# A change to a kernel

A Trainium2 kernel in raw Bass. Each change is traced through the code before it is run; then its result is given, and at the end why.

## The inputs

From the reference program:

~~~python
D_MODEL = 1024
BATCH = 1
SEQ = 1024
DEPTH = 1
DEC_BATCH = 8
DEC_SEQ = 4
PAST_LEN = 8192
PAGE_SIZE = 128
D_MIX = D_MODEL
D_ATTN = D_MIX // 2
D_CONV = D_MIX - D_ATTN
HEAD_DIM = 64
N_HEADS = D_ATTN // HEAD_DIM
N_KV_HEADS = 2
GROUP = N_HEADS // N_KV_HEADS
KV_DIM = N_KV_HEADS * HEAD_DIM
WINDOW = 128
ATTN_BLOCK = WINDOW
WIN_BUF = min(WINDOW, PAST_LEN)
CONV_W = 3
IN_SPLITS = (D_ATTN, D_ATTN + KV_DIM, D_ATTN + 2 * KV_DIM,
             D_ATTN + 2 * KV_DIM + D_CONV, D_ATTN + 2 * KV_DIM + 2 * D_CONV)
IN_COLS = D_ATTN + 2 * KV_DIM + 3 * D_CONV
N_ADA = 6
PEER_HEADS = 8
N_KEYS = 128
N_EXPERTS = N_KEYS * N_KEYS
PEER_TOPK = 16
D_KEY = 256
D_HALF = D_KEY // 2
PEER_BLOCK = 256
EPS = 1e-6
NEG_INF = -1e30
kernel_name = 'hymba_conv_swa_peer_step'
_drawn_inputs = setup_inputs
def setup_inputs(seed: int = 0) -> dict:
    key = jax.random.key(seed)
    ks = jax.random.split(key, 20)
    def nrm(k, shape, scale):
        return jax.random.normal(k, shape, jnp.float32) * scale
    return {
        'x_prompt': nrm(ks[0], (BATCH, SEQ, D_MODEL), 1.0),
        'x_sample': nrm(ks[1], (DEC_BATCH, DEC_SEQ, D_MODEL), 1.0),
        'c_prompt': nrm(ks[2], (BATCH, D_MODEL), 1.0),
        'c_sample': nrm(ks[3], (DEC_BATCH, D_MODEL), 1.0),
        'cache_k': nrm(ks[4], (DEPTH, DEC_BATCH, WIN_BUF, N_KV_HEADS, HEAD_DIM), 1.0),
        'cache_v': nrm(ks[5], (DEPTH, DEC_BATCH, WIN_BUF, N_KV_HEADS, HEAD_DIM), 1.0),
        'state_conv': nrm(ks[6], (DEPTH, DEC_BATCH, CONV_W - 1, D_CONV), 1.0),
        'norm_mix_g': 1.0 + nrm(ks[7], (DEPTH, D_MODEL), 0.05),
        'norm_ffn_g': 1.0 + nrm(ks[8], (DEPTH, D_MODEL), 0.05),
        'w_ada': nrm(ks[9], (DEPTH, D_MODEL, N_ADA * D_MODEL), 0.5 * D_MODEL ** -0.5),
        'b_ada': nrm(ks[10], (DEPTH, N_ADA * D_MODEL), 0.01),
        'w_in': nrm(ks[11], (DEPTH, D_MODEL, IN_COLS), D_MODEL ** -0.5),
        'conv_w': nrm(ks[12], (DEPTH, CONV_W, D_CONV), CONV_W ** -0.5),
        'attn_sinks': nrm(ks[13], (DEPTH, N_HEADS), 1.0),
        'w_out': nrm(ks[14], (DEPTH, D_MIX, D_MODEL), D_MIX ** -0.5),
        'peer_wq': nrm(ks[15], (DEPTH, D_MODEL, PEER_HEADS * D_KEY), D_MODEL ** -0.5),
        'peer_keys': nrm(ks[16], (DEPTH, PEER_HEADS, 2, N_KEYS, D_HALF), D_HALF ** -0.5),
        'peer_u': nrm(ks[17], (DEPTH, N_EXPERTS, D_MODEL), D_MODEL ** -0.5),
        'peer_v': nrm(ks[18], (DEPTH, N_EXPERTS, D_MODEL), 1.0),
        'norm_final_g': 1.0 + nrm(ks[19], (D_MODEL,), 0.05),
    }
def setup_inputs(seed=0):
    import zlib
    import numpy as np
    out = dict(_drawn_inputs(seed))
    spreads = {}
    factors = {'attn_sinks': 4.31}
    for name, (base, spread) in spreads.items():
        noise = np.random.default_rng([zlib.crc32(name.encode()), seed]).standard_normal(out[name].shape)
        drawn = base * np.exp(spread * noise) if base else spread * noise
        out[name] = jnp.asarray(drawn.astype(out[name].dtype))
    for name, factor in factors.items():
        out[name] = (out[name] * factor).astype(out[name].dtype)
    return out
~~~

## The kernel

This version passes the check below. Parts that the changes do not touch are left out, as marked.

~~~python
from contextlib import ExitStack
import numpy as np
import concourse.bass as bass
from concourse import mybir
D = 1024
KT = D // 128
SEQ, NS, TS = 1024, 8, 4
NSAMP = NS * TS
T = SEQ + NSAMP
PT = SEQ // 128
TT = PT + 1
AHEAD = 3
DH, NH, NKV = 64, 8, 2
GRP = NH // NKV
WIN = 128
DC = 512
CT = DC // 128
INC = 512 + 256 + 3 * DC
NADA = 6
PH, NK, TOPK = 8, 128, 16
CAND = TOPK * TOPK
GT = 32
GROUPS = T // GT
HU = PH // 2
UNITS = 2 * GROUPS
EPS = 1e-6
NEG = -1e30
LOW = -3.0e38
RING = 8
UB = 2
NU = TOPK // UB
UBUFS = RING // UB
VB = 4
NV = TOPK // VB
VBUFS = RING // VB
# ... lines 36 to 38 left out
ALU = mybir.AluOpType
ACT = mybir.ActivationFunctionType
AX = mybir.AxisListType
def rows_of(t):
    return 128 if t < PT else NSAMP
ORDER = [0, 1, 2, 3, 4, 5] + [base + c for c in range(CT) for base in (6, 10, 14)]
LATER = PT - AHEAD
FIRST = 8 * AHEAD
CA = AHEAD * 128
NA = CA + NSAMP
NB = LATER * 128
HALF = ((0, 384), (384, NB))
EARLY = list(range(AHEAD)) + [PT]
NORMED = EARLY + list(range(AHEAD, PT))
BATCH = (slice(0, len(EARLY)), slice(len(EARLY), TT))
BESIDE = [("VN", 0), ("KN", 0), ("CK", 0), ("S", 0), ("S", 1), ("SA", 0), ("SB", 0), ("P", 0), ("P", 1), ("V", 0), ("S", 2), ("SC", 0),
          ("S", 3), ("SD", 0), ("P", 2), ("SA", 1), ("SB", 1), ("P", 3), ("V", 1), ("S", 4), ("SC", 1), ("S", 5), ("SD", 1), ("P", 4),
          ("P", 5), ("V", 2)]
AFTER = [("UT", 0), ("K", 0), ("K", 1), ("K", 2)]
def woven():
    parts = [("T", AHEAD - 1)] + [("X", t) for t in range(AHEAD, PT)] + [("Q", h) for h in range(PH)] + [("W", q) for q in range(4)]
    parts += [("I", 2 * pos + half) for pos in range(len(ORDER)) for half in range(2)] + [("VN", 1), ("KN", 1), ("UT", 1)]
    for blk in range(AHEAD, PT):
        n = 2 * blk
        parts += [("S", n), ("P", n - 1), ("V", blk - 1), ("S", n + 1), ("P", n)] if blk > AHEAD else [("S", n), ("S", n + 1), ("P", n)]
    parts += [("P", 2 * PT - 1), ("V", PT - 1)]
    for t in range(AHEAD, TT):
        parts += [("H0", t), ("H1", t)]
        if t > AHEAD:
            parts.append(("T", t - 1))
    return parts + [("T", TT - 1)]
WOVEN = woven()
PIECES = BESIDE + AFTER + WOVEN
AT = {piece: i for i, piece in enumerate(PIECES)}
EV = [sum(kind != "H0" for kind, _ in PIECES[:i]) for i in range(len(PIECES) + 1)]
BESIDE_AT = {(6 + q // 2, q % 2): [i for i in range(len(BESIDE)) if i * 24 // len(BESIDE) == q] for q in range(24)}
WB = len(BESIDE) + len(AFTER)
LOAD = {"T": 2, "X": 2, "Q": 7, "W": 2, "VN": 1, "KN": 1, "UT": 1, "S": 2, "P": 2, "V": 2, "H0": 7, "H1": 7}
FIT, MOST = 9, (1, 3, 2, 1)
# ... lines 78 to 92 left out
GAPS = gaps()
def gap(n, q):
    return GAPS[n][q] if 0 <= n < len(GAPS) else []
def build(nc, a, out):
    ctx = ExitStack()
    with ctx:
        def sb(name, shape, dt=f32):
            return ctx.enter_context(nc.sbuf_tensor(name, shape, dt))
        def sem(name):
            return ctx.enter_context(nc.semaphore(name))
        mod_d = nc.dram_tensor("mod_d", (1 + NS, NADA * D), f32, kind="Internal").ap()
        x1_d = nc.dram_tensor("x1_d", (T, D), f32, kind="Internal").ap()
        h2T_d = nc.dram_tensor("h2T_d", (PT, 128, D), f32, kind="Internal").ap()
        sc_d = nc.dram_tensor("sc_d", (FIRST, 128, 2 * NK), f32, kind="Internal").ap()
        arena = sb("arena", [128, 51360])
        def R(off, *shape, p=128):
            n = int(np.prod(shape))
            v = arena[0:p, off:off + n]
            if len(shape) == 2:
                v = v.rearrange("p (a b) -> p a b", a=shape[0])
            if len(shape) == 3:
                v = v.rearrange("p (a b c) -> p a b c", a=shape[0], b=shape[1])
            return v
# ... lines 116 to 139 left out
        S = [R(47264 + 1024 * i, GRP, 256) for i in range(2)]
# ... lines 141 to 175 left out
        ident, sel = sb("ident", [128, 128]), sb("sel", [128, NSAMP])
# ... lines 177 to 208 left out
        PS = ctx.enter_context(nc.psum_tensor("PS", [128, 8, 512], f32))
# ... lines 210 to 234 left out
        def x_rows(t):
            return a["x_prompt"][t * 128:(t + 1) * 128, :] if t < PT else a["x_sample"]
        def x1_rows(t):
            return x1_d[t * 128:t * 128 + rows_of(t), :]
        def in_cols(ct):
            return [(ct * 64, 64), (256 + ct * 64, 64)] if ct < 4 else [(ct * 128, 128)]
        def evA(pos):
            return sum(ORDER[i] < 14 for i in range(pos + 1))
        def evD(pos):
            return sum(ORDER[i] >= 14 for i in range(pos + 1))
        def win_count(pos):
            return 16 * sum(len(in_cols(ORDER[i])) for i in range(pos % 4, pos + 1, 4))
        def ada_buf(i):
            return i if i < 8 else i % 4
        def ada_load(i):
            return 16 * sum(ada_buf(j) == ada_buf(i) for j in range(i + 1))
        def take(sem_of, count):
            return sem_of[count % 3], 16 * (count // 3 + 1)
        @block.sync
        def _(sp):
# ... lines 255 to 259 left out
            def load_wada(i):
                if i >= 8:
                    sp.wait_ge(s["pe_mod"], max(j for j in range(i) if ada_buf(j) == ada_buf(i)) + 1)
                sp.dma_start(wada[ada_buf(i)], wv[i % 8, :, (i // 8) * 2048:(i // 8 + 1) * 2048]).then_inc(wada_ld[ada_buf(i)], 16)
            def load_win(pos):
                if pos >= 4:
                    sp.wait_ge(s["pe_p2"], pos - 3)
                n = 0
                for c0, w in in_cols(ORDER[pos]):
                    sp.dma_start(win[pos % 4][:, :, n:n + w], wv2[:, :, c0:c0 + w]).then_inc(win_ld[pos % 4], 16)
                    n += w
            def load_sample_bias(kv):
                sp.dma_start(biasS, a["alibi_s"][:, kv, :].rearrange("p (n c) -> p n c", n=NS)).then_inc(s["biasS_ld"], 16)
# ... lines 273 to 313 left out
            def load_scores(m):
                sp.wait_ge(s["idx_ready"], m - 1)
                if m >= 8:
                    q = (m - 8) // 4
                    sp.wait_ge(sc2_st[q % 2], 16 * (q // 2 + 1))
                sp.dma_start(scb[m % 2], sc_d[m, :, :].rearrange("p (a b) -> p a b", a=2)).then_inc(sc_ld[m % 2], 16)
            def load_h2T(t):
                sp.wait_ge(s["h2r_ev"], 4 * (t - 1))
                sp.wait_ge(h2T_st[t % 2], 16 * (t // 2))
                sp.dma_start(h2T[t % 2], h2T_d[t, :, :].rearrange("p (k c) -> p k c", k=KT)).then_inc(h2T_ld[t % 2], 16)
            def load_x1(t):
                sp.dma_start(x2b[0:rows_of(t), :], x1_rows(t)).then_inc(s["x1_ld"], 16)
            def put_out(f):
                sp.wait_ge(s["y_out"], f + 1)
                dst = out["y_prompt"][f * 128:(f + 1) * 128, :] if f < PT else out["y_sample"]
                sp.dma_start(dst, x2b[0:rows_of(f), :]).then_inc(s["out_st"], 16)
                if f + 1 < TT:
                    sp.wait_ge(s["out_st"], 16 * (f + 1))
                    sp.wait_ge(x1_st[(f + 1) % 2], 16 * ((f + 1) // 2 + 1))
                    load_x1(f + 1)
# ... lines 334 to 366 left out
            for j in range(TS):
                sp.dma_start(g2s[j:NSAMP:TS, :], mod_d[1:9, 5 * D:6 * D]).then_inc(s["g2s_ld"], 16)
            for f in range(2, TT):
                if f + 2 < PT:
# ... lines 371 to 378 left out
        def _(po):
# ... lines 380 to 404 left out
            def conv(acc, tap, src, gate, c):
                nonlocal seq
                po.tensor_scalar(acc, src(0), cw[:, 0, c:c + 1], None, ALU.mult).then_inc(s["conv_step"], 1)
                for j in (1, 2):
                    po.tensor_scalar(tap, src(j), cw[:, j, c:c + 1], None, ALU.mult).then_inc(s["conv_step"], 1)
                    po.wait_ge(s["conv_step"], seq + 2 * j)
                    po.tensor_tensor(acc, acc, tap, ALU.add).then_inc(s["conv_step"], 1)
                    po.wait_ge(s["conv_step"], seq + 2 * j + 1)
                po.tensor_tensor(gate, gate, acc, ALU.mult).then_inc(s["conv_step"], 1)
                seq += 6
                po.wait_ge(s["conv_step"], seq)
            def tiles(v):
                return v.rearrange("p (t c) -> p t c", c=128)
            def prompt_conv(c, lo, hi):
                conv(tiles(cg[c % 2][:, lo:hi]), tiles(tap[:, lo:hi]), lambda j: tiles(uP[:, c, j + lo:j + hi]), zall[:, lo // 128:hi // 128, 4 + c, :], c)
# ... lines 420 to 435 left out
            def gather_u(m, b):
                if b == 0:
                    po.wait_ge(s["idx_ready"], m + 1)
                if m * NU + b >= UBUFS:
                    po.wait_ge(s["dots_done"], m * NU + b + 1 - UBUFS)
                for k in range(b * UB, (b + 1) * UB):
                    po.indirect_dma_start(
                        out=Ur[:, k % RING, :], out_offset=None, in_=a["peer_u"],
                        in_offset=bass.IndirectOffsetOnAxis(ap=eid[m % 4][:, k:k + 1], axis=0),
                    ).then_inc(u_ld[b % UBUFS], 16)
            def gather_v(m, b):
                if m == 0 and b == 0:
                    po.wait_ge(s["pe_o"], AHEAD)
                if m * NV + b >= VBUFS:
                    po.wait_ge(s["pv_done"], m * NV + b + 1 - VBUFS)
                for k in range(b * VB, (b + 1) * VB):
                    po.indirect_dma_start(
                        out=Vr[:, k % RING, :], out_offset=None, in_=a["peer_v"],
                        in_offset=bass.IndirectOffsetOnAxis(ap=eid[m % 4][:, k:k + 1], axis=0),
                    ).then_inc(v_ld[b % VBUFS], 16)
            def gather_last(q):
                po.wait_ge(s["dots_done"], (UNITS - 1) * NU + 6 + 2 * q)
                for k in range(q * VB, (q + 1) * VB):
                    po.indirect_dma_start(
                        out=Ur[:, k % RING, :], out_offset=None, in_=a["peer_v"],
                        in_offset=bass.IndirectOffsetOnAxis(ap=eid[(UNITS - 1) % 4][:, k:k + 1], axis=0),
                    ).then_inc(last_ld[q], 16)
# ... lines 463 to 476 left out
            for q in (2, 3):
                po.wait_ge(s["pv_done"], (UNITS - 2) * NV + q + 1)
                for k in range(q * VB, (q + 1) * VB):
                    po.indirect_dma_start(
                        out=Vr[:, k % RING, :], out_offset=None, in_=a["peer_v"],
                        in_offset=bass.IndirectOffsetOnAxis(ap=eid[(UNITS - 1) % 4][:, k:k + 1], axis=0),
                    ).then_inc(v_ld[q % VBUFS], 16)
        @block.tensor
        def _(pe):
            mm = pe.matmul
            pe.wait_ge(s["const_ld"], 16 * NCONST)
            for k in range(KT):
                last = pe.transpose(PS[:, 0, k * 9:(k + 1) * 9], crow[:, k * 128:(k + 1) * 128], ident[0:9, 0:9])
            last = pe.transpose(PS[:, 0, 72:72 + 3 * CT], cwn[:, :], ident[0:3 * CT, 0:3 * CT])
            last.then_inc(s["ct_ps"], 1)
            pe.wait_ge(s["ct_done"], 1)
            def modulate(i):
                k, bank = i % 8, (1, 4, 5)[i // 8]
                pe.wait_ge(wada_ld[ada_buf(i)], ada_load(i))
                for j in range(4):
                    last = mm(PS[32 * j:32 * j + 9, bank, :], cT[:, k, :], wada[ada_buf(i)][:, j * 512:(j + 1) * 512], start=k == 0, stop=k == KT - 1)
                last.then_inc(s["pe_mod"], 1)
            def turn(e):
                t = EARLY[e]
                r, b = rows_of(t), 4 + 2 * (e % 2)
                pe.wait_ge(s["h_done"], e + 1)
                if e >= 2:
                    pe.wait_ge(s["hT_ev"], e - 1)
                for k in range(KT):
                    last = pe.transpose(PS[:, b + k // 4, (k % 4) * r:(k % 4 + 1) * r], xt[t][:, k * 128:(k + 1) * 128], ident[0:r, 0:r])
                last.then_inc(s["pe_hT"], 1)
            def piece(i):
                kind, n = PIECES[i]
                pe.wait_ge(s["piece_ev"], EV[i])
                if kind == "VN":
# ... lines 512 to 514 left out
                    for t in range(count):
                        last = pe.transpose(PS[:, 6 + t // 4, (t % 4) * 128:(t % 4 + 1) * 128], src[:, t * 128:(t + 1) * 128], ident[:, :])
                if kind == "KN" and n:
                    last = pe.transpose(PS[:, 6, 0:128], kT[:, SEQ - 128:SEQ], ident[:, :])
                if kind == "KN" and n == 0:
                    pe.transpose(PS[0:NSAMP, 6, 0:128], vT[:, CA:NA], ident[:, :])
                    pe.transpose(PS[0:NSAMP, 6, 128:256], kT[:, SEQ:T], ident[:, :])
                    pe.wait_ge(s["state_ld"], 16)
                    for c in range(CT):
                        last = pe.transpose(PS[:, 7, c * 16:(c + 1) * 16], stn[:, c * 128:(c + 1) * 128], ident[0:16, 0:16])
                if kind == "CK":
                    pe.wait_ge(s["cache_ld"], 32)
                    for m in range(NS):
                        last = pe.transpose(PS[:, 6 + m // 4, (m % 4) * 128:(m % 4 + 1) * 128], cKn[:, m, :], ident[:, :])
                if kind == "S":
                    blk, p = n // 2, n % 2 * 64
                    lo = 128 if blk == 0 else 0
                    for h in range(GRP):
                        last = mm(PS[:, 6 + h // 2, (h % 2) * 256 + lo:(h % 2 + 1) * 256], zq[blk][p:p + 64, h, :],
                                  kT[p:p + 64, (blk - 1) * 128 + lo:(blk + 1) * 128], start=True, stop=True)
                if kind == "P":
                    pe.wait_ge(s["p_done"], n + 1)
                    for half in ((1,) if n < 2 else (0, 1)):
                        for h in range(GRP):
                            last = pe.transpose(PS[:, 6 + half, h * 128:(h + 1) * 128], S[n % 2][:, h, half * 128:(half + 1) * 128], ident[:, :])
                if kind == "V":
                    for kv in range(NKV):
                        p = kv * 64
                        for half in ((1,) if n == 0 else (0, 1)):
                            last = mm(PS[p:p + 64, 6, :], vnat[:, n - 1 + half, p:p + 64], PTb[kv][:, half, :],
                                      start=half == (1 if n == 0 else 0), stop=half == 1)
                if kind == "SA":
                    p = n * 64
                    pe.wait_ge(s["q16_done"], 1)
                    for m in range(NS):
                        last = mm(PS[0:16, 6 + m // 4, (m % 4) * 128:(m % 4 + 1) * 128], q16[p:p + 64, m, :], cKT[p:p + 64, m, :], start=True, stop=True)
                if kind == "SB":
                    p = n * 64
                    for m in range(NS):
                        last = mm(PS[0:16, 6, m * 32:(m + 1) * 32], q16[p:p + 64, m, :], kT[p:p + 64, SEQ:T], start=True, stop=True)
                if kind == "SC":
                    pe.wait_ge(s["sp_done"], n + 1)
                    for m in range(NS):
                        pe.transpose(PS[:, 6, m * 16:(m + 1) * 16], SS[:, m, 0:128], ident[0:16, 0:16])
                        last = pe.transpose(PS[0:NSAMP, 7, m * 16:(m + 1) * 16], SS[:, m, 128:160], ident[0:16, 0:16])
                if kind == "SD":
                    p = n * 64
                    mm(PS[p:p + 64, 6, 0:NS * 16], vnat[0:NSAMP, PT, p:p + 64], PTn.rearrange("p n c -> p (n c)"), start=True, stop=False)
                    for m in range(NS):
                        last = mm(PS[p:p + 64, 6, m * 16:(m + 1) * 16], cVn[:, m, p:p + 64], PTc[:, m, :], start=False, stop=m == NS - 1)
                if kind == "UT" and n == 0:
                    pe.wait_ge(s["utail_done"], 1)
                    for c in range(CT):
                        last = pe.transpose(PS[0:16, 7, c * 128:(c + 1) * 128], utail[:, c, :], ident[:, :])
                if kind == "UT" and n:
                    for c in range(CT):
                        last = pe.transpose(PS[0:2, 6, c * 128:(c + 1) * 128], uB[:, c, NB:NB + 2], ident[:, :])
                if kind == "X":
                    pe.wait_ge(s["h_done"], len(EARLY) + n - AHEAD + 1)
                    for k in range(KT):
                        last = pe.transpose(PS[:, 6 + k // 4, (k % 4) * 128:(k % 4 + 1) * 128], xt[n][:, k * 128:(k + 1) * 128], ident[:, :])
                if kind == "Q":
                    pe.wait_ge(*take(wqA_ld, PH - 3 + n))
                    for half in range(2):
                        for t in (1, 2):
                            for k in range(KT):
                                last = mm(PS[:, 6 + n % 2, half * 256 + (t - 1) * 128:half * 256 + t * 128],
                                          wqA[(PH - 3 + n) % 3][:, k, half * 128:(half + 1) * 128], (h2T[1] if t == 1 else h2T2)[:, k, :],
                                          start=k == 0, stop=k == KT - 1)
                if kind == "W":
                    for m in range(4 * n, 4 * n + 4):
                        col, u, at = m // 2 * GT, m % 2, m % 2 * 256
                        for j in range(HU):
                            h = HU * u + j
                            for half in range(2):
                                last = mm(PS[j * GT:(j + 1) * GT, 6 + m % 4 // 2, at + half * 128:at + (half + 1) * 128],
                                          qA12[:, 2 * h + half, col:col + GT], keysT[:, 2 * h + half, :], start=True, stop=True)
                if kind == "I":
                    pos, half = n // 2, n % 2
# ... lines 594 to 596 left out
                    for k in range(KT):
                        last = mm(PS[:, 6 + half, 0:hi - lo], winB[pos % 3][:, k, :], hTB[:, k, lo:hi], start=k == 0, stop=k == KT - 1)
                if kind == "K":
                    pe.wait_ge(s["keys_ld"], 32)
                    for c in range(PH):
                        last = pe.transpose(PS[:, 6 + c // 4, (c % 4) * 128:(c % 4 + 1) * 128], keysN[min(n, 1)][:, c, :], ident[:, :])
                if kind in ("H0", "H1"):
                    half, r = int(kind[1]), rows_of(n)
# ... lines 605 to 608 left out
                    for k in range(KT):
                        last = mm(PS[0:r, 6 + half, :], zq[n][:, k, :], wout[:, k, half * 512:(half + 1) * 512], start=k == 0, stop=k == KT - 1)
                if kind == "T":
                    r, h2 = rows_of(n), h2B if n >= AHEAD else h2A[n]
                    pe.wait_ge(s["h2_done"], n + 1)
                    for k in range(KT):
                        last = pe.transpose(PS[:, 6 + k // 4, (k % 4) * r:(k % 4 + 1) * r], h2[0:r, k * 128:(k + 1) * 128], ident[0:r, 0:r])
                last.then_inc(s["piece_pe"], 1)
            for i in range(4):
# ... lines 618 to 623 left out
            for c in range(4):
                last = pe.transpose(PS[:, 0, c * 128:(c + 1) * 128], modrow[:, 0, c * 128:(c + 1) * 128], ident[:, :])
            last.then_inc(s["pe_modT"], 1)
            for pos in range(len(ORDER)):
# ... lines 628 to 633 left out
                for k in range(KT):
                    if pos == 0:
                        pe.wait_ge(s["hT_sc"], k + 2)
                    last = mm(PS[:, pos % 4, 0:NA], win[pos % 4][:, k, :], hT[:, k, :], start=k == 0, stop=k == KT - 1)
                    if k % 4 == 3:
                        if k == KT - 1:
# ... lines 640 to 644 left out
            def project(t, bank):
                for half in range(2):
                    for k in range(KT - 1):
                        mm(PS[:, bank + half, :], zq[t][:, k, :], woutA[:, k, half * 512:(half + 1) * 512], start=k == 0, stop=False)
                pe.wait_ge(*((s["z_convA"], 1) if t == 0 else (s["conv_done"], CT)))
                for half in range(2):
                    last = mm(PS[:, bank + half, :], zq[t][:, 7, :], woutA[:, 7, half * 512:(half + 1) * 512], start=False, stop=True)
                last.then_inc(s["pe_o"], 1)
            def turn_h2(t):
                pe.wait_ge(s["h2_done"], t + 1)
                for k in range(KT):
                    last = pe.transpose(PS[:, 2 - 2 * t + k // 4, (k % 4) * 128:(k % 4 + 1) * 128], h2A[t][:, k * 128:(k + 1) * 128], ident[:, :])
                last.then_inc(s["pe_h2T"], 1)
            pe.wait_ge(s["wout_ld"], 48)
# ... lines 659 to 668 left out
            pe.wait_ge(s["piece_ev"], EV[AT["K", 2]])
            def replicate(g):
                pe.wait_ge(s["h2r_ev"], g + 1)
                if g:
                    pe.wait_ge(s["dots_done"], 2 * g * NU)
                for k in range(KT):
                    last = pe.transpose(PS[:, 4 + k // 4, (k % 4) * 128:(k % 4 + 1) * 128], h2r[:, k, :], ident[:, :])
                last.then_inc(s["rep_done"], 1)
            def first_queries(h):
                pe.wait_ge(*take(wqA_ld, h))
                if h >= 2:
                    pe.wait_ge(s["qA_ev"], h - 1)
                for half in range(2):
                    for k in range(KT):
                        last = mm(PS[:, 6 + h % 2, half * 128:(half + 1) * 128], wqA[h % 3][:, k, half * 128:(half + 1) * 128],
                                  h2T[0][:, k, :], start=k == 0, stop=k == KT - 1)
                last.then_inc(s["pe_qA"], 1)
            def first_scores(m):
                col, u = m // 2 * GT, m % 2
                pe.wait_ge(s["qA_ev"], HU * u + HU)
                if m >= 2:
                    pe.wait_ge(s["sA_ev"], m - 1)
                for j in range(HU):
                    h = HU * u + j
                    for half in range(2):
                        last = mm(PS[j * GT:(j + 1) * GT, 2 + m % 2, half * 128:(half + 1) * 128], qA0[:, 2 * h + half, col:col + GT],
                                  keysE[:, 2 * j + half, :] if u else keysT[:, 2 * h + half, :], start=True, stop=True)
                last.then_inc(s["pe_sA"], 1)
            for h in range(HU):
                first_queries(h)
            first_scores(0)
            pe.wait_ge(s["mod_ev"], 3)
            replicate(0)
            for h in range(HU, PH):
                first_queries(h)
# ... lines 704 to 713 left out
            turn_h2(1)
            pe.wait_ge(s["qA_ev"], PH)
            def queries(t, h):
                i, r = (t - AHEAD) * PH + h, rows_of(t)
                if i:
                    pe.wait_ge(s["qn_ev"], i)
                if t == AHEAD:
                    pe.wait_ge(wq_ld[h // 2], 16)
                if h == 0 and t < PT:
                    pe.wait_ge(h2T_ld[t % 2], 16 * (t // 2))
                rhs = h2T[t % 2] if t < PT else h2TS
                for half in range(2):
                    c = 2 * h + half
                    for k in range(KT):
                        last = mm(PS[:, 6, half * r:(half + 1) * r], wq[:, k, c * 128:(c + 1) * 128], rhs[:, k, :], start=k == 0, stop=k == KT - 1)
                last.then_inc(s["pe_qn"], 1)
            def scores(m):
                t, c, u = m // 8, m // 2 % 4, m % 2
                pe.wait_ge(s["qn_ev"], (t - AHEAD) * PH + HU * u + HU)
                if m > FIRST:
                    pe.wait_ge(s["sn_ev"], m - FIRST)
                for j in range(HU):
                    h = HU * u + j
                    for half in range(2):
                        last = mm(PS[j * GT:(j + 1) * GT, 7, half * 128:(half + 1) * 128], qT4[t % 2][:, 2 * h + half, c * GT:(c + 1) * GT],
                                  keysT[:, 2 * h + half, :], start=True, stop=True)
                last.then_inc(s["pe_sn"], 1)
            def weigh(m, q):
                pe.wait_ge(s["diag_ready"], m + 1)
                rows = Vr
                if m < UNITS - 1:
                    pe.wait_ge(v_ld[q % VBUFS], 16 * VB * ((m * NV + q) // VBUFS + 1))
                elif q < 2:
                    pe.wait_ge(last_ld[q], 16 * VB)
                    rows = Ur
                else:
                    pe.wait_ge(v_ld[q % VBUFS], 16 * VB * (m * NV // VBUFS + 1))
                if q == 0 and m % 2 == 0 and m >= 2:
                    pe.wait_ge(s["y_ev"], m // 2)
                for half in range(2):
                    for k in range(q * VB, (q + 1) * VB):
                        j = k % 4
                        last = mm(PS[j * GT:(j + 1) * GT, half, :], dsel[m % 2][:, k, :], rows[:, k % RING, half * 512:(half + 1) * 512],
                                  start=m % 2 == 0 and q == 0, stop=m % 2 == 1 and q == NV - 1)
                last.then_inc(s["pv_done"], 1)
            def combine(g):
                pe.wait_ge(s["y_ev"], g + 1)
                if g % 4 == 0 and g:
                    pe.wait_ge(s["fin_rd"], g // 4)
                p = g % 4 * GT
                for half in range(2):
                    last = mm(PS[p:p + GT, 2 + half, :], sel[:, :], Yp[:, half * 512:(half + 1) * 512], start=True, stop=True)
                last.then_inc(s["pe_cmb"], 1)
            pe.wait_ge(s["table_ld"], 16 * NTAB)
            pe.wait_ge(s["x1_done"], AHEAD)
            pe.wait_ge(s["h2T_ev"], 2)
            for n in range(UNITS + 2):
                t, h = (n + 9) // 8, (n + 9) % 8
                if n % 2 == 0 and 0 < n < UNITS:
                    replicate(n // 2)
                for q in range(NV):
                    for i in gap(n, q)[:1]:
                        piece(i)
                    if q == 1 and n % 2 == 1 and n >= 3:
                        combine((n - 3) // 2)
                    for i in gap(n, q)[1:]:
                        piece(i)
                    if n in (FIRST - 2, FIRST - 1):
                        queries(AHEAD, HU * (n - FIRST + 2) + q)
                    if q == NV - 1 and FIRST <= n + 2 < UNITS:
                        scores(n + 2)
                    if q == NV - 1 and n == FIRST - 1 or q == 1 and n >= FIRST and t < TT:
                        queries(t, h)
                    if 1 <= n <= UNITS:
                        weigh(n - 1, q)
        @block.scalar
        def _(ac):
            act_ = ac.activation
            def square_sum(junk, x, r, par, done):
                act_(junk[0:r, :], x, ACT.Square, accum_out=ss[0:r, par, 0:1])
                ac.drain()
                act_(ss[0:r, par, 1:2], ss[0:r, par, 0:1], ACT.Sqrt, scale=1.0 / D, bias=epsb[0:r, :]).then_inc(done, 1)
            for t in EARLY:
                ac.dma_start(xt[t], x_rows(t)).then_inc(x_ld[0], 16)
            ac.wait_ge(s["ct_ps"], 1)
            ac.wait_ge(s["ticked"], 1)
            cps = PS[:, 0, 0:72].rearrange("p (k n) -> p k n", k=KT)
            act_(cexp, cps, ACT.Exp, scale=-1.0).then_inc(s["cexp_done"], 1)
            def squares(b):
                tiles = (EARLY, range(AHEAD, PT))[b]
                ac.wait_ge(x_ld[b], 16 * len(tiles))
                for t in tiles:
                    r = rows_of(t)
                    col = NORMED.index(t)
                    act_(sqj[0:r, :], xt[t], ACT.Square, accum_out=ss9[0:r, col:col + 1])
                    ac.drain()
                act_(rin9[:, 0, BATCH[b]], ss9[:, BATCH[b]], ACT.Sqrt, scale=1.0 / D, bias=epsb[:, :])
                ac.drain().then_inc(s["ss9_done"], 1)
            squares(0)
            wqv = a["peer_wq"].rearrange("(k p) c -> p k c", p=128)
            wv2 = a["w_in"].rearrange("(k p) c -> p k c", p=128)
            def store_mod(g):
                ac.wait_ge(s["mod_ev"], g + 1)
                for j in range(4):
                    ac.dma_start(mod_d[:, 2048 * g + 512 * j:2048 * g + 512 * (j + 1)], modrow[32 * j:32 * j + 9, g, :]).then_inc(s["mod_st"], 16)
            for e, t in enumerate(EARLY):
                r, c0, b = rows_of(t), e * 128, 4 + 2 * (e % 2)
                ac.wait_ge(s["pe_hT"], e + 1)
                act_(hT[:, 0:4, c0:c0 + r], PS[:, b, 0:4 * r].rearrange("p (k r) -> p k r", k=4), ACT.Copy)
                act_(hT[:, 4:8, c0:c0 + r], PS[:, b + 1, 0:4 * r].rearrange("p (k r) -> p k r", k=4), ACT.Copy).then_inc(s["hT_ev"], 1)
            squares(1)
            def take_projection(pos):
                ct = ORDER[pos]
                src = PS[:, pos % 4, 0:NA]
                ac.wait_ge(s["pe_p2"], pos + 1)
                if ct >= 12:
                    ac.wait_ge(s["conv_done"], ct - 11)
                if ct == 4:
                    act_(kT[:, 0:CA], src[:, 0:CA], ACT.Copy)
                    last = act_(kT[:, SEQ:T], src[:, CA:NA], ACT.Copy)
                elif ct == 5 or ct >= 10:
# ... lines 835 to 840 left out
            def load_wqA(j):
                h = j % PH
                ac.dma_start(wqA[j % 3], wqv[:, :, h * 256:(h + 1) * 256]).then_inc(wqA_ld[j % 3], 16)
            def load_winB(pos):
                n = 0
                for c0, w in in_cols(ORDER[pos]):
                    ac.dma_start(winB[pos % 3][:, :, n:n + w], wv2[:, :, c0:c0 + w]).then_inc(winB_ld[pos % 3], 16)
                    n += w
            def x1_load(t):
                ac.dma_start(x1B[t % 2][0:rows_of(t), :], x_rows(t)).then_inc(x4_ld[t % 2], 16)
            def x1_store(t, src):
                ac.dma_start(x1_rows(t), src).then_inc(x1_st[t % 2], 16)
            def piece(i):
# ... lines 854 to 882 left out
                if kind == "H1":
# ... lines 884 to 891 left out
                    if n == 4:
                        ac.wait_ge(s["piece_pe"], i + 1)
                        for v, part in enumerate((2, 4, 3)):
                            for j in range(TS):
                                ac.dma_start(vecS[v][j:NSAMP:TS, :], mod_d[1:9, part * D:(part + 1) * D]).then_inc(s["vecS_ld"], 16)
                    return
                ac.wait_ge(s["piece_pe"], i + 1)
# ... lines 899 to 905 left out
                if kind == "SC":
                    act_(PTc, PS[:, 6, 0:NS * 16].rearrange("p (n c) -> p n c", n=NS), ACT.Copy)
                    last = act_(PTn, PS[0:NSAMP, 7, 0:NS * 16].rearrange("p (n c) -> p n c", n=NS), ACT.Copy)
                if kind == "SD":
                    p = n * 64
# ... lines 911 to 973 left out
            def spread(g):
                if g:
                    ac.wait_ge(s["rep_done"], g)
                t, c = g // 4, g % 4
                if 2 <= t < PT and c == 0:
                    ac.wait_ge(h2T_ld[t % 2], 16 * (t // 2))
                src = h2T[t % 2][:, :, c * GT:(c + 1) * GT] if t < PT else h2TS[:, :, :]
                act_(h2r.rearrange("p k (j i) -> p k j i", j=4), src.unsqueeze(2).to_broadcast([128, KT, 4, GT]), ACT.Copy).then_inc(s["h2r_ev"], 1)
            def first_squares(t):
                ac.wait_ge(s["x1_done"], t + 1)
                square_sum(h2A[1] if t == 1 else zq[t].rearrange("p a b -> p (a b)"), x1A[t], 128, t % 2, s["ss4_done"])
                x1_store(t, x1A[t])
            def take_h2(t):
                ac.wait_ge(s["pe_h2T"], t + 1)
                for half in range(2):
                    last = act_(h2T[t][:, 4 * half:4 * half + 4, :], PS[:, 2 - 2 * t + half, :].rearrange("p (k r) -> p k r", k=4), ACT.Copy)
                last.then_inc(s["h2T_ev"], 1)
# ... lines 991 to 997 left out
            def exps(m):
                par = m % 2
                ac.wait_ge(s["idx_ready"], m + 1)
                act_(gex[:, par, :], best[:, par, :], ACT.Exp, bias=nbest[:, par, :],
                     accum_out=gsum[:, par:par + 1]).then_inc(s["exp_done"], 1)
            def take_first_queries(h):
                ac.wait_ge(s["pe_qA"], h + 1)
                act_(qA0[:, 2 * h:2 * h + 2, :], PS[:, 6 + h % 2, 0:256].rearrange("p (a b) -> p a b", a=2), ACT.Copy).then_inc(s["qA_ev"], 1)
                if h + 3 < PH:
                    load_wqA(h + 3)
            def take_first_scores(m):
                ac.wait_ge(s["pe_sA"], m + 1)
                dst = scb[m] if m < 2 else stage[m - 2]
                act_(dst, PS[:, 2 + m % 2, 0:256].rearrange("p (a b) -> p a b", a=2), ACT.Copy).then_inc(s["sA_ev"], 1)
# ... lines 1012 to 1018 left out
            for m in range(2, 8):
                take_first_scores(m)
            exps(0)
            def take_queries(t, h):
                i, r = (t - AHEAD) * PH + h, rows_of(t)
                ac.wait_ge(s["pe_qn"], i + 1)
                act_(qT4[t % 2][:, 2 * h:2 * h + 2, 0:r], PS[:, 6, 0:2 * r].rearrange("p (a b) -> p a b", a=2), ACT.Copy).then_inc(s["qn_ev"], 1)
            def take_scores(m):
                ac.wait_ge(s["pe_sn"], m - FIRST + 1)
                ac.wait_ge(s["idx_ready"], m - 1)
                act_(scb[m % 2], PS[:, 7, 0:256].rearrange("p (a b) -> p a b", a=2), ACT.Copy).then_inc(s["sn_ev"], 1)
            def gelu(m):
                ac.wait_ge(s["dots_done"], (m + 1) * NU)
                act_(gel[:, m % 2, :], act[:, m % 2, :], ACT.Gelu).then_inc(s["gelu_done"], 1)
            def selectors(m):
                par = m % 2
                if m >= 2:
                    ac.wait_ge(s["pv_done"], (m - 1) * NV)
                ac.wait_ge(s["w_ready"], m + 1)
                for k in range(TOPK):
                    last = act_(dsel[par][:, k, :], sel[:, :], ACT.Copy, scale=wgt[:, par, k:k + 1])
                last.then_inc(s["diag_ready"], 1)
            def take_y(g):
                ac.wait_ge(s["pv_done"], min(2 * g + 2, UNITS) * NV)
                if g:
                    ac.wait_ge(s["pe_cmb"], g)
                if g == 0:
                    ac.wait_ge(s["sc_st"], 16)
                for half in range(2):
                    last = act_(Yp[:, half * 512:(half + 1) * 512], PS[:, half, :], ACT.Copy)
                last.then_inc(s["y_ev"], 1)
            for n in range(UNITS + 2):
                t, h = (n + 9) // 8, (n + 9) % 8
                if n == 0:
                    first_squares(1)
                if n == 1:
                    take_h2(1)
                    first_squares(2)
                if 1 <= n <= UNITS:
                    gelu(n - 1)
                left = gap(n - 1, NV - 1)
                after_weight = [i for i in left if PIECES[i][0] in ("S", "H1", "KN", "VN", "UT")]
                for i in left:
                    if i not in after_weight:
                        piece(i)
                if n % 2 == 1 and n + 1 < UNITS:
                    spread((n + 1) // 2)
                if n % 2 == 1 and n >= 3:
                    take_y((n - 3) // 2)
                if 1 <= n <= UNITS:
                    selectors(n - 1)
                for i in after_weight:
                    piece(i)
                for q in range(NV - 1):
                    for i in gap(n, q):
                        piece(i)
                if n in (FIRST - 2, FIRST - 1):
                    for h2 in range(HU * (n - FIRST + 2), HU * (n - FIRST + 3)):
                        take_queries(AHEAD, h2)
                if n >= FIRST and t < TT:
                    take_queries(t, h)
                if FIRST <= n + 2 < UNITS:
                    take_scores(n + 2)
                if n == FIRST - 1:
                    take_queries(t, h)
                if n + 1 < UNITS:
                    exps(n + 1)
                if n == UNITS + 1 or (n >= 9 and n % 8 == 1):
                    f = PT if n == UNITS + 1 else (n - 9) // 8
                    ac.wait_ge(s["y_sum"], f + 1)
                    r = rows_of(f)
                    square_sum(fjunk[min(f, 2)], x2b[0:r, :], r, 2, s["fin_ss"])
        @block.vector
        def _(ve):
            def inv_rms(par, r):
                ms, root, y0, t, y1 = (rin[0:r, i:i + 1] for i in range(5))
                ve.tensor_scalar(ms, ss[0:r, par, 0:1], 1.0 / D, EPS, ALU.mult, ALU.add)
                ve.reciprocal(y0, ss[0:r, par, 1:2])
                ve.drain()
                ve.scalar_tensor_tensor(t, y0, y0, ms, ALU.mult, ALU.mult)
                ve.drain()
                ve.tensor_scalar(t, t, -0.5, 1.5, ALU.mult, ALU.add)
                ve.drain()
                ve.tensor_tensor(rinv[0:r, 1:2], y0, t, ALU.mult)
                ve.drain()
            ve.memset(tickv[:, :], 0.0)
            ve.memset(epsb[:, :], EPS)
            ve.memset(ss9[:, :], 1.0)
            ve.memset(PS[:, 1, :], 0.0)
            ve.memset(R(28832, 2048), 0.0)
            ve.drain().then_inc(s["ticked"], 1)
            ve.wait_ge(s["cexp_done"], 1)
            ve.tensor_scalar(cexp, cexp, 1.0, None, ALU.add)
            ve.drain()
            ve.reciprocal(cexp, cexp)
            ve.drain()
# ... lines 1115 to 1132 left out
            def add_bias(g):
                ve.wait_ge(s["pe_mod"], 8 * (g + 1))
                ve.tensor_tensor(modrow[:, g, :], PS[:, (1, 4, 5)[g], :], brow[:, g, :], ALU.add)
                ve.drain()
                if g != 1:
                    rows = slice(64, 128) if g == 0 else slice(0, 64)
                    ve.scalar_tensor_tensor(modrow[rows, g, :], modrow[rows, g, :], 1.0, grow[rows, :], ALU.add, ALU.mult)
                ve.drain().then_inc(s["mod_ev"], 1)
            def normalise(t):
                col = NORMED.index(t)
                ve.tensor_scalar(xt[t], xt[t], rin9[0:rows_of(t), 2, col:col + 1], None, ALU.mult).then_inc(s["h_done"], 1)
# ... lines 1144 to 1162 left out
            def take_conv_input(c):
                src = PS[:, (8 + 3 * c) % 4, :]
                ve.wait_ge(s["p2_evA"], 6 + 2 * c + 2)
                ve.wait_ge(s["pe_p2"], 8 + 3 * c + 1)
                ve.tensor_tensor(uP[:, c, 2:2 + CA], src[:, 0:CA], cg[c % 2][:, 0:CA], ALU.mult)
                ve.tensor_tensor(uS[:, c, :, 2:2 + TS], src[:, CA:NA].rearrange("p (n t) -> p n t", n=NS),
                                 cg[c % 2][:, CA:NA].rearrange("p (n t) -> p n t", n=NS), ALU.mult).then_inc(s["p2_evD"], 1)
            def later_conv(c):
                ve.drain()
                ve.tensor_scalar(acc, uB[:, c, 0:NB], cw[:, 0, c:c + 1], None, ALU.mult)
                for j in (1, 2):
                    ve.drain()
                    ve.scalar_tensor_tensor(acc, uB[:, c, j:j + NB], cw[:, j, c:c + 1], acc, ALU.mult, ALU.add)
                ve.drain()
                gate = zall[:, AHEAD:PT, 4 + c, :]
                ve.tensor_tensor(gate, gate, acc.rearrange("p (t c) -> p t c", c=128), ALU.mult).then_inc(s["convB_done"], 1)
            def soft2(n):
                par, lo = n % 2, 128 if n < 2 else 0
                ve.wait_ge(s["e_done"], n + 1)
                ve.tensor_tensor(rs[:, par, :], rs[:, par, :], esk[:, par, :], ALU.add)
                ve.drain()
                ve.reciprocal(rs[:, par, :], rs[:, par, :])
                ve.drain()
                ve.tensor_tensor(S[par][:, :, lo:256], S[par][:, :, lo:256],
                                 rs[:, par, :].unsqueeze(2).to_broadcast([128, GRP, 256 - lo]), ALU.mult).then_inc(s["p_done"], 1)
            def sample_soft2(kv):
                ve.wait_ge(s["se_done"], kv + 1)
                ve.tensor_reduce(sden[:, :], SS, AX.X, ALU.add)
                ve.drain()
                ve.tensor_tensor(sden[:, :], sden[:, :], ses[:, :], ALU.add)
                ve.drain()
                ve.reciprocal(sden[:, :], sden[:, :])
                ve.drain()
                ve.tensor_tensor(SS, SS, sden[:, :].unsqueeze(2).to_broadcast([16, NS, 160]), ALU.mult).then_inc(s["sp_done"], 1)
            def residual(t, bank, x1, g1):
                r = rows_of(t)
                ps = PS[0:r, bank:bank + 2, :].rearrange("p b c -> p (b c)")
                ve.tensor_tensor(ps, ps, g1, ALU.mult)
                if t >= AHEAD:
                    ve.wait_ge(x4_ld[t % 2], 16 * ((t - AHEAD) // 2 + 1))
                ve.drain()
                return ve.tensor_tensor(x1, x1, ps, ALU.add)
            def norm2(t, h2, x1, scale, shift):
                r = rows_of(t)
                ve.wait_ge(s["ss4_done"], t + 1)
                inv_rms(t % 2, r)
                ve.scalar_tensor_tensor(h2, x1, rinv[0:r, 1:2], scale, ALU.mult, ALU.mult)
                ve.drain()
                ve.tensor_tensor(h2, h2, shift, ALU.add).then_inc(s["h2_done"], 1)
            def piece(i):
# ... lines 1213 to 1251 left out
                if kind == "KN" and n == 0:
                    ve.tensor_copy(vnat[0:NSAMP, PT, :], PS[0:NSAMP, 6, 0:128])
                    ve.tensor_copy(kn8, PS[0:NSAMP, 6, 128:256])
                    for c in range(CT):
                        ve.tensor_copy(uS[:, c, :, 0:2], PS[:, 7, c * 16:(c + 1) * 16].rearrange("p (n t) -> p n t", n=NS))
# ... lines 1257 to 1324 left out
            def first_residual(t):
                ve.wait_ge(s["pe_o"], t + 1)
                residual(t, 2 - 2 * (t % 2), x1A[t], vecA[0]).then_inc(s["x1_done"], 1)
            def first_norm(t):
                if t == 2:
                    ve.wait_ge(s["pe_h2T"], 1)
                norm2(t, h2A[t], x1A[t], vecA[1], vecA[2])
# ... lines 1332 to 1336 left out
            def top(m, piece):
                par, sc = m % 2, scb[m % 2]
                if piece == 0:
                    if m < 2:
                        ve.wait_ge(s["sA_ev"], m + 1)
                    elif m < FIRST:
                        ve.wait_ge(sc_ld[m % 2], 16 * (m // 2))
                    else:
                        ve.wait_ge(s["sn_ev"], m - FIRST + 1)
                    for p in range(2):
                        ve.max(topv[:, p, 0:8], sc[:, p, :])
# ... lines 1348 to 1392 left out
                    ve.scalar_tensor_tensor(eid[m % 4][:, :], ef[:, 0, :], float(NK), ef[:, 1, :], ALU.mult, ALU.add).then_inc(s["idx_ready"], 1)
            def dots(m, b):
                ve.wait_ge(u_ld[b % UBUFS], 16 * UB * ((m * NU + b) // UBUFS + 1))
                for k in range(b * UB, (b + 1) * UB):
                    last = ve.tensor_tensor_reduce(out=Ur[:, k % RING, :], in0=Ur[:, k % RING, :], in1=hP, scale=1.0, scalar=0.0, op0=ALU.mult,
                                                   op1=ALU.add, accum_out=act[:, m % 2, k:k + 1])
                last.then_inc(s["dots_done"], 1)
            def weight(m):
                par = m % 2
                ve.wait_ge(s["exp_done"], m + 1)
                ve.reciprocal(grec[:, par:par + 1], gsum[:, par:par + 1])
                ve.wait_ge(s["gelu_done"], m + 1)
                ve.drain()
                ve.scalar_tensor_tensor(wgt[:, par, :], gex[:, par, :], grec[:, par:par + 1], gel[:, par, :],
                                        ALU.mult, ALU.mult).then_inc(s["w_ready"], 1)
# ... lines 1408 to 1420 left out
            def normed(f):
                r = rows_of(f)
                ve.wait_ge(s["fin_ss"], f + 1)
                inv_rms(2, r)
                ve.scalar_tensor_tensor(x2b[0:r, :], x2b[0:r, :], rinv[0:r, 1:2], gfv[0:r, :], ALU.mult, ALU.mult).then_inc(s["y_out"], 1)
# ... lines 1426 to 1455 left out
def constants():
# ... lines 1457 to 1470 left out
    return {"ident": np.eye(128, dtype=np.float32), "sel": np.tile(np.eye(NSAMP, dtype=np.float32), (4, 1)),
            "iota": np.tile(np.arange(TOPK, dtype=np.float32), (128, 1)), "alibi_p": alibi_p,
            "alibi_s": alibi_s.reshape(16, NKV, NS * 160)}
_SHAPES = {
# ... lines 1475 to 1480 left out
_OUTS = {
# ... lines 1482 to 1486 left out
def kernel(**inputs):
# ... lines 1488 to 1494 left out
    a = {n[3:]: nc.dram_tensor(n, v.shape, _mybir.dt.from_np(v.dtype), kind="ExternalInput").ap() for n, v in arrays.items()}
    out = {n: nc.dram_tensor(f"out_{n}", shape, _mybir.dt.float32, kind="ExternalOutput").ap() for n, (shape, _) in _OUTS.items()}
# ... lines 1497 to 1500 left out
~~~

## The check

Each version is built for the chip and then run in the instruction-level simulator with its race detector on. The run must end, and the outputs must be finite and agree with the reference within bounds. A version can fail by a data race, a semaphore race, a deadlock, NaN or inf, wrong values, a read of memory that it has not written, or a refusal by the build. The simulator fills memory that was never written with NaN and refuses most reads of bytes that still belong to an earlier tile.

## Change 1, to the kernel above

~~~diff
--- before.py
+++ after.py
@@ -756,6 +756,8 @@
                         last = mm(PS[j * GT:(j + 1) * GT, half, :], dsel[m % 2][:, k, :], rows[:, k % RING, half * 512:(half + 1) * 512],
                                   start=m % 2 == 0 and q == 0, stop=m % 2 == 1 and q == NV - 1)
                 last.then_inc(s["pv_done"], 1)
+            def follow():
+                mm(PS[0:NSAMP, 7, 384:512], sel[:, :], ident[:, :], start=True, stop=True)
             def combine(g):
                 pe.wait_ge(s["y_ev"], g + 1)
                 if g % 4 == 0 and g:
@@ -771,6 +773,8 @@
                 t, h = (n + 9) // 8, (n + 9) % 8
                 if n % 2 == 0 and 0 < n < UNITS:
                     replicate(n // 2)
+                    if n >= FIRST:
+                        follow()
                 for q in range(NV):
                     for i in gap(n, q)[:1]:
                         piece(i)
@@ -786,6 +790,8 @@
                         queries(t, h)
                     if 1 <= n <= UNITS:
                         weigh(n - 1, q)
+                        if n >= FIRST:
+                            follow()
         @block.scalar
         def _(ac):
             act_ = ac.activation
~~~

### Trace

1. The hunks.
 - Hunk 1 adds `follow()` on TensorE: `sel` [128,32] and `ident` [128,128] give a [32,128] result in `PS[0:NSAMP, 7, 384:512]`, start and stop both true, with no semaphore.
 - Hunk 2 calls it after `replicate(n // 2)` when n is even and `n >= FIRST`.
 - Hunk 3 calls it after each `weigh(n - 1, q)` when `n >= FIRST`.

2. Trip counts. GROUPS = 1056/32 = 33, UNITS = 66, FIRST = 24, and the loop runs n = 0..67. Hunk 2 fires for n = 24, 26, ..., 64. Hunk 3 fires for n = 24..66, four times each. At n = 67 neither fires.

3. Are the operands legal and loaded? Contraction is 128, output partitions 32, moving width 128, and the result is fp32 in PSUM. Columns 384..511 are bytes 1536..2047, the end of one 2 KiB bank. `combine` already uses `sel[:, :]` as stationary operand, and the transposes use `ident[:, :]`. Both are tensors of their own outside `arena`; PE waits on `const_ld` and `table_ld` before this loop. Legality holds.

4. Does `start=True` damage an accumulation? It clears the written-bits of bank 7, partitions 0-31. The bank's other user at this stage is `scores`, at `PS[j * GT:(j + 1) * GT, 7, half * 128:(half + 1) * 128]`, columns 0..255, each matmul with `start=True, stop=True`. No sum stays open there. `weigh` accumulates in banks 0 and 1, outside the cleared region. The values are untouched by the bit clear.

5. Does any reader consume columns 384..511? ScalarE's `take_scores` reads `PS[:, 7, 0:256]`. Repeated `follow` writes are all TensorE and land in issue order, as the Trainium skill's PSUM page states for matmuls. Byte overlap with the score traffic is absent. The placement of pieces comes from `gaps`, partly left out, so bank 7 pieces past n = 24 cannot be judged.

6. Is bank 7 itself exclusive between engines? The PSUM page states that a TensorE write and a ScalarE read in one bank and 32-partition quadrant collide, disjoint columns included. `follow` writes quadrant 0 of bank 7; `take_scores` reads all four quadrants. Ordering is therefore needed by bank, despite the free columns.

7. First trip, n = 24.
 - q = 0: `weigh(23, 0)` waits `diag_ready >= 24`, raised by `selectors(23)` in ScalarE trip 24. `take_scores(25)` sits in ScalarE trip 23, earlier on that strict FIFO queue. The `follow` calls after weigh q = 0, 1, 2 have that earlier read behind them.
 - q = 3: PE issues `scores(26)`, which waits `sn_ev >= 2` and increments `pe_sn` to 3. It then issues `weigh(23, 3)` and `follow()`.
 - ScalarE's `take_scores(26)` waits `pe_sn >= 3` and `idx_ready >= 25`, then reads bank 7 and raises `sn_ev` to 3.

8. Can `follow` at q = 3 be held behind that read? `weigh(23, 3)` waits `diag_ready >= 24`, already reached, and a `v_ld` count for gathered rows of unit 23. `follow` waits for nothing. The next PE wait on `sn_ev >= 3` is in `scores(27)`, a trip later. So `pe_sn` releases ScalarE while PE proceeds through eight matmuls to `follow`. If ScalarE is still waiting for `idx_ready`, the read can meet the write. The matmuls give distance in time but no edge.

9. Could the gathers carry the edge indirectly? `gather_v(23, 3)` waits `pv_done`; `gather_u` waits `idx_ready`. An edge to the read of unit 26 would need `top(26)`, the consumer of `sn_ev >= 3`. The Pool main order is left out, but no printed wait for unit 23 requires unit 26's indices.

10. Hunk 2, n = 26: `replicate(13)` waits `h2r_ev >= 14` and `dots_done >= 208`. `spread(13)` runs in ScalarE trip 25 before `take_scores(27)`, so `h2r_ev` does not cover that read. Nothing printed makes `dots_done` cover it either.

11. Middle and last: at n = 40, q = 3, `scores(42)` precedes `follow` in the same pattern. From n = 64 no scores remain, so the last exposed pair is at n = 63 and the start of n = 64.

12. Could the extra matmuls stall anything? They wait on nothing and signal nothing, so counts are unchanged and a hang has no source.

13. Forecast: values, counts and operands hold. The fault is `follow` writing bank 7, quadrant 0, unordered with `take_scores(n + 2)`, first at n = 24, q = 3. A PSUM bank conflict is the likely first failure. The doubt is that the bytes are disjoint and the matmuls separate the accesses in time, so a byte-only detector would let it through.

Verdict before the run: it fails with a data race (chance of passing: 36 in 100).

### Result

The version failed with a data race.

~~~text
PsumBankConflict: PSUM bank conflict (core 0): PE WRITE(PS) and the earlier Activation READ(PS) both use PSUM bank 7, partitions 0-31, and nothing orders them: the earlier instruction is Activation instruction #822 and engine PE is only synchronized with Activation instructions through #821.
Prior Instruction I-15457 : ACT Activation wait:S[idx_ready]>=24 out=[dt.float32@arena_set+35744:[[51360, 128], [1, 256]]] in=[dt.float32@PS_set+3584:[[4096, 128], [1, 256]], 0, 1, 0] func=ActivationFunctionType.Copy  update:S[sn_ev]++1
Current Instruction I-11013 :  PE Matmult out=[dt.float32@PS_set+3968:[[4096, 32], [1, 128]]] in=[dt.float32@ident_set:[[128, 128], [1, 128]], dt.float32@sel_set:[[32, 128], [1, 32]]] start_tensor_calc=True stop_tensor_calc=True tile_size=(128, 32) tile_position=(0, 0) 
~~~

## Trying a fix

The earlier access is ScalarE's bank 7 read: its wait `idx_ready` >= 24 is `m - 1` of `take_scores(25)`, in ScalarE trip 23. TensorE's write at PS offset 3968 is `follow()`, column 384 of bank 7. Its first call is hunk 2's at n = 24, before the q = 3 place in step 13; step 10 described the pattern only for n = 26. `replicate(12)` waits `h2r_ev` >= 13, which `spread(12)` raises earlier in trip 23, so PE knows #821 but not #822. The hunk 2 call set it off. Steps 8 and 11 name the second place, after `scores(n + 2)`. With bank and matmuls kept, a repair must order every `follow` against the ScalarE reads of all scores issued so far; a wait for `sn_ev` does that. One counted wait inside `follow` mends both callers and keeps bank and matmuls.

~~~diff
--- before.py
+++ after.py
@@ -757,5 +757,6 @@
                                   start=m % 2 == 0 and q == 0, stop=m % 2 == 1 and q == NV - 1)
                 last.then_inc(s["pv_done"], 1)
-            def follow():
+            def follow(issued):
+                pe.wait_ge(s["sn_ev"], min(issued, UNITS) - FIRST)
                 mm(PS[0:NSAMP, 7, 384:512], sel[:, :], ident[:, :], start=True, stop=True)
             def combine(g):
@@ -775,5 +776,5 @@
                     replicate(n // 2)
                     if n >= FIRST:
-                        follow()
+                        follow(n + 2)
                 for q in range(NV):
                     for i in gap(n, q)[:1]:
@@ -792,5 +793,5 @@
                         weigh(n - 1, q)
                         if n >= FIRST:
-                            follow()
+                            follow(n + 2 + (q == NV - 1))
         @block.scalar
         def _(ac):
~~~

At n = 24 the first wait is `sn_ev` >= 2, which covers `take_scores(25)`; after `scores(26)` it is 3. `min` stops the count at 42, the last value raised. The main risk is a deadlock. `take_scores(n + 2)` precedes `selectors(n)` on ScalarE, and the next trip's `weigh(n, 0)` needs those selectors anyway, so the waits only come earlier. A left-out piece still using bank 7 late would be a second fault, but the score matmuls already share that bank. Chance of passing: 91 in 100.

The patched version passed the check.

The run passed, so the counted waits closed the reported pair; no run tested the q = 3 wait alone, and the patched version was not run on a chip. The patch cures the fault and keeps all the `follow` matmuls. It gives up PE running ahead of `take_scores`.

"so PE knows #821" does not follow from `spread(12)`: `qn_ev` >= 8 in `scores(25)` likely covers it. "every `follow`" is too wide: `diag_ready` already orders q = 0 to 2.

## Why change 1 failed

Two engines must not touch one bank and 32-partition quadrant at once, disjoint columns included; that is the rule of the PSUM page of the Trainium skill, and the check applies it by bank and partitions. Before the change, bank 7 was protected at this stage by the `sn_ev` wait in `scores`. `diag_ready` 24 would cover the read, but it is waited on only afterwards, in `weigh(23, 0)`.

On a chip, an overlap in time would raise `PSUM_COLLISION` and could corrupt the scores read, by that page; whether they overlap was not run.

The trace in hindsight. The forecast was right. Steps 6 and 8 decided it: the bank rule, and a `follow` with no edge to `take_scores`. Step 13 is false in "first at n = 24, q = 3": the first unordered call is at the top of n = 24, after `replicate(12)`. Step 10 had the right mechanism but began at n = 26. The q = 3 pair of step 8 is open by the printed waits, though the Pool order behind `v_ld` is left out; the failing run stopped before it, and the patched version orders it too, so no run shows it failing. The message settles step 13's doubt about a byte-only detector. Step 5's pieces rest on left-out `gaps`. Step 9 is too narrow in "would need `top(26)`": a later ScalarE increment, such as `exp_done` from `exps(25)`, which follows `take_scores(26)` in trip 24, could carry such an edge too; no run tested that.

To carry over. When a matmul into unused columns of a shared PSUM bank is added, check that each call is ordered after the other engine's last access to that bank and quadrant, and before its next one, starting with the very first call.
